# A change to a kernel

A Trainium2 kernel in Tile. Each change is traced through the code before it is run; then its result is given, and at the end why.

## The inputs

From the reference program:

~~~python
D_MODEL = 1024
BATCH = 1
SEQ = 512
DEPTH = 1
N_META = 16
HEAD_DIM = 64
SWA_Q_HEADS = D_MODEL // (2 * HEAD_DIM)
SWA_KV_HEADS = max(SWA_Q_HEADS // 4, 1)
SWA_GROUP = SWA_Q_HEADS // SWA_KV_HEADS
FOX_HEADS = D_MODEL // (2 * HEAD_DIM)
SWA_Q_W = SWA_Q_HEADS * HEAD_DIM
SWA_KV_W = SWA_KV_HEADS * HEAD_DIM
FOX_W = FOX_HEADS * HEAD_DIM
D_MIX = SWA_Q_W + FOX_W
OFF_QA = SWA_Q_W
OFF_KA = OFF_QA + SWA_KV_W
OFF_VA = OFF_KA + SWA_KV_W
OFF_QB = OFF_VA + FOX_W
OFF_KB = OFF_QB + FOX_W
OFF_VB = OFF_KB + FOX_W
D_PROJ = OFF_VB + FOX_HEADS
WINDOW = 128
BLOCK = 128
N_BUCKETS = 32
MAX_DISTANCE = 128
D_FF = -(-8 * D_MODEL // (3 * 256)) * 256
EPS = 1e-6
NEG_INF = -1e30
DEPTH_2 = 2
CONF_WIDTH = 512
CONF_KERNEL = 31
SC_WIDTH = 512
SC_KERNEL = 3
MLA_HEADS = 8
QK_NOPE = 64
QK_ROPE = 32
V_HEAD = 64
Q_LORA = 384
KV_LORA = 256
MLA_WIDTH = MLA_HEADS * V_HEAD
ROPE_THETA = 10000.0
Q_BLOCK = 128
N_BRANCH = 3
LN_EPS = 1e-5
RMS_EPS = 1e-6
ADA_SCALE = 0.5
def setup_inputs(seed=0):
    out = dict(first_inputs(seed))
    for name, value in second_inputs(seed + 1).items():
        if name != "x":
            out[name + "_2"] = value
    return out
def setup_inputs(seed=0):
    import zlib
    import numpy as np
    out = dict(_drawn_inputs(seed))
    spreads = {}
    factors = {'sinks': 8.0,
     'b_ada_2': 4.742,
     'conv_a_w_2': 3.335,
     'conv_a_b_2': 8.0,
     'ln_a_g_2': 8.0,
     'ln_a_b_2': 8.0,
     'w_a_out_2': 3.112,
     'q_norm_g_2': 8.0,
     'kv_norm_g_2': 8.0,
     'w_uq_2': 8.0,
     'w_ukv_2': 5.327,
     'w_c_out_2': 5.282}
    for name, (base, spread) in spreads.items():
        noise = np.random.default_rng([zlib.crc32(name.encode()), seed]).standard_normal(out[name].shape)
        drawn = base * np.exp(spread * noise) if base else spread * noise
        out[name] = __import__('jax').numpy.asarray(drawn.astype(out[name].dtype))
    for name, factor in factors.items():
        out[name] = (out[name] * factor).astype(out[name].dtype)
    return out
~~~

## The kernel

This version passes the check below. Parts that the changes do not touch are left out, as marked.

~~~python
from contextlib import ExitStack
import numpy as np
import concourse.bass as bass
import concourse.tile as tile
from concourse import mybir
from concourse._compat import with_exitstack
F32 = mybir.dt.float32
F32R = mybir.dt.float32r
BF16 = mybir.dt.bfloat16
I32 = mybir.dt.int32
AF = mybir.ActivationFunctionType
ALU = mybir.AluOpType
AX = mybir.AxisListType
PSUM = bass.MemoryType.PSUM
DRAM = bass.MemoryType.DRAM
P = 128
D = 1024
S = 512
NM = 16
L = S + NM
NB = S // P
KD = D // P
DFF = 2816
KF = DFF // P
SL = 544
WC = 1040
BIG = 1e30
# ... lines 28 to 33 stand in the diff
        ep = lambda **k: ctx.enter_context(tc.tile_pool(**k))
        self.const = ep(name="const", bufs=1)
        self.wp = ep(name="wp", bufs=3)
        self.rowp = ep(name="rowp", bufs=3)
        self.ap = ep(name="ap", bufs=57)
        self.lp = ep(name="lp", bufs=3)
        self.tp = ep(name="tp", bufs=2)
        self.fp = ep(name="fp", bufs=4)
        self.qp = ep(name="qp", bufs=2)
        self.smp = ep(name="smp", bufs=32)
        self.mmp = ep(name="mmp", bufs=4, space=PSUM)
        self.spp = ep(name="spp", bufs=3, space=PSUM)
        self.pvp = ep(name="pvp", bufs=1, space=PSUM)
        self.dram = ep(name="dram", bufs=1, space=DRAM)
        self.n = 0
        self.bg = []
        self.rate = 0
        self.ahead = AHEAD
# ... lines 52 to 54 left out
    def slab(self, dt=F32, name="a"):
        return self.ap.tile([P, SL], dt, tag="a", name=self.nm(name))
    def tmp(self, dt=F32, name="f"):
        return self.fp.tile([P, SL], dt, tag="f", name=self.nm(name))
    def lrow(self, dt=F32, name="L"):
        return self.lp.tile([P, 2 * SL], dt, tag="L", name=self.nm(name))
    def ptile(self, name="pT"):
        return self.tp.tile([P, 512], F32, tag="pT", name=self.nm(name))
    def quarter(self, name):
        return self.qp.tile([P, P], F32, tag=name, name=self.nm(name))
    def junk(self, n=512):
        return self.qp.tile([P, 512], BF16, tag="junk", name=self.nm("junk"))[:, :n]
    def row(self, name="row"):
        return self.rowp.tile([P, D], F32, tag="row", name=self.nm(name))
    def small(self, n=8, dt=F32, name="sm"):
        return self.smp.tile([P, 8], dt, tag="sm", name=self.nm(name))[:, :n]
    def mm(self, name="mm"):
        return self.mmp.tile([P, 512], F32, tag="mm", name=self.nm(name))
    def sps(self, name="s"):
        return self.spp.tile([P, 512], F32, tag="s", name=self.nm(name))
    def pvs(self, name="pv"):
        return self.pvp.tile([P, 512], F32, tag="pv", name=self.nm(name))
    def cst(self, shape, dt=F32, name="c"):
        return self.const.tile(shape, dt, tag=self.nm(name), name=self.nm(name))
    def mm3(self, ps, w, x, start, stop):
        (wh, wl), (xh, xl) = w, x
        mm = self.nc.tensor.matmul
        mm(ps, lhsT=wh, rhs=xh, start=start, stop=False)
        mm(ps, lhsT=wh, rhs=xl, start=False, stop=False)
        mm(ps, lhsT=wl, rhs=xh, start=False, stop=stop)
    def wload(self, parts, n):
        nc = self.nc
        with self.tc.high_priority(offset=self.ahead):
            raw = self.wp.tile([P, WC], F32, tag="raw", name=self.nm("raw"))
            for dst, src in parts:
                nc.sync.dma_start(dst(raw), src)
            hi = self.wp.tile([P, WC], F32R, tag="hi", name=self.nm("whi"))
            lo = self.wp.tile([P, WC], F32R, tag="lo", name=self.nm("wlo"))
            nc.scalar.copy(hi[:, :n], raw[:, :n])
            nc.vector.tensor_tensor(lo[:, :n], raw[:, :n], hi[:, :n].bitcast(F32), op=ALU.subtract)
        return hi, lo
    def wrows(self, src):
# ... lines 97 to 103 stand in the diff
                h, l = self.slab(F32R, "wrh")[:, :512], self.slab(F32R, "wrl")[:, :512]
                nc.scalar.copy(h, raw[:, sl])
                nc.vector.tensor_tensor(l, raw[:, sl], h.bitcast(F32), op=ALU.subtract)
                hi.append(h)
                lo.append(l)
        return hi, lo
    def wcols(self, w, c0, n, kt=KD):
        hi, lo = self.wload(
            [(lambda r: r[:, :kt * n].rearrange("p (k c) -> p k c", k=kt),
# ... lines 113 to 118 stand in the diff
            nc.scalar.copy(hi, src)
            nc.vector.tensor_tensor(lo, src, hi.bitcast(F32), op=ALU.subtract)
        else:
            nc.scalar.activation(hi, src, AF.Copy, scale=scale)
            nc.vector.scalar_tensor_tensor(lo, src, scale, hi.bitcast(F32), op0=ALU.mult, op1=ALU.subtract)
    def rsqrt(self, v, n):
        nc = self.nc
        ts, stt = nc.vector.tensor_scalar, nc.vector.scalar_tensor_tensor
        q = v.shape[0]
# ... lines 128 to 131 left out
        for _ in range(3):
# ... lines 133 to 145 left out
    def bcast_row(self, dst, src, parts=P, eng=None):
# ... lines 147 to 149 left out
        for _ in range(k):
            if self.bg:
                self.bg.pop(0)()
    def pipeline(self, first, second, fillers, lead=1):
        n, credit, fillers = len(first), 0.0, list(fillers)
        rate = len(fillers) / (n + lead)
        for i in range(n + lead):
            if i < n:
                first[i]()
            if i >= lead:
                second[i - lead]()
            credit += rate
            while credit >= 1.0 and fillers:
                fillers.pop(0)()
                credit -= 1.0
        for f in fillers:
            f()
# ... lines 167 to 177 left out
        self.ident = self.cst([P, P], F32, "ident")
# ... lines 179 to 182 left out
        raw = self.lrow(F32, "vrows")
# ... lines 184 to 194 left out
        self.identb = self.cst([P, P], BF16, "idb")
        self.maskb = self.cst([P, P], BF16, "mkb")
# ... lines 197 to 199 left out
        ps = self.pvs("vps")
# ... lines 201 to 205 left out
    def squares(self, src, a, b, dve=False):
# ... lines 207 to 215 left out
        s2 = self.small(2, F32, "s2")
# ... lines 217 to 220 left out
        hi = [self.slab(F32R, "hnh") for _ in range(KD)]
        lo = [self.slab(F32R, "hnl") for _ in range(KD)]
        self.hn = list(zip(hi, lo))
# ... lines 224 to 246 left out
        ps = self.pvs("mT")
# ... lines 248 to 251 left out
        nc.vector.tensor_tensor(mt, km(ps), self.g_mix.unsqueeze(2).to_broadcast([P, KD, NM]), op=ALU.mult)
# ... lines 253 to 260 left out
        self.hnm = []
        for half in range(2):
# ... lines 263 to 269 left out
    def swa_bias(self):
# ... lines 271 to 285 left out
        quad = lambda a, n, c: bass.AP(Ed.tensor, Ed.offset + a, [[1, P], [L, n], [1, c]])
        Hm = self.quarter("pm")
        nc.sync.dma_start(Hm.rearrange("p (h m) -> p h m", h=8), quad(384, 8, NM))
        pm = self.pvs("Jm")
        nc.tensor.matmul(pm[:, :P], lhsT=self.anti, rhs=Hm, start=True, stop=True)
        self.bias = []
        for g in range(4):
            H = self.slab(F32, "hank")[:, :512]
            nc.sync.dma_start(H.rearrange("p (h k) -> p h k", h=2), quad(2 * g * L, 2, 256))
            ps = self.sps("J")
# ... lines 296 to 302 stand in the diff
                nc.scalar.copy(B[:, 288:416], w[:, P:])
                self.bias.append(B)
    def hnr(self, k, a, b):
        return self.hn[k][0][:, a:b], self.hn[k][1][:, a:b]
    HALVES = ((0, 272), (272, 528))
    def k_half(self, h):
        (a, b), w = self.HALVES[h], self.wk
        for k in range(KD):
            self.mm3(self.kps[h][:, :b - a], (w[0][:, k], w[1][:, k]), self.hnr(k, a, b), k == 0, k == KD - 1)
    def q_load(self, i):
        w_in = self.t["w_in"][0]
# ... lines 314 to 336 left out
        for ps, (a, b) in zip(kps, self.HALVES):
            nc.scalar.copy(kf[:, a:b], ps[:, :b - a])
        self.ka = []
# ... lines 340 to 348 left out
        self.qa = [self.q_out(ps) for ps in qps]
        for i in (2, 3):
            self.qa.append(self.proj_q(*self.q_load(i)))
    def proj_q(self, hi, lo):
        ps = self.mm("q")
        for k in range(KD):
            self.mm3(ps, (hi[:, k], lo[:, k]), self.hnr(k, NM, L), k == 0, k == KD - 1)
        return self.q_out(ps)
    def q_out(self, ps):
        qh, ql = self.slab(F32R, "qh"), self.slab(F32R, "ql")
        self.split(qh[:, :512], ql[:, :512], ps, scale=-0.125)
        return qh, ql
    def proj_v(self):
        nc, t = self.nc, self.t
        w_in = t["w_in"][0]
        self.vb = [self.slab(F32, "vb") for _ in range(NB)]
# ... lines 365 to 375 stand in the diff
                if half == 0:
                    parts = [((lambda r, v=v: v(r)[:, :, :P]), src(640, P)),
                             ((lambda r, v=v: v(r)[:, :, P:324]), src(1792, 196))]
                else:
                    parts = [((lambda r, v=v: v(r)), src(1988, 324))]
# ... lines 381 to 415 stand in the diff
        fv = lambda z: z[:, :40].rearrange("p (b h) -> p b h", b=5)
        bf = self.small(8, F32, "bf")
        self.bcast_row(bf, t["b_forget"][0])
        f, a = fv(self.quarter("pm")), fv(self.quarter("pm"))
        nc.vector.tensor_tensor(f, fl, bf.unsqueeze(1).to_broadcast([P, 5, 8]), op=ALU.add)
        nc.vector.scalar_tensor_tensor(a, f, -1.0, f, op0=ALU.mult, op1=ALU.max)
        nc.scalar.activation(a, a, AF.Exp, scale=-1.0)
        nc.scalar.activation(a, a, AF.Ln, bias=1.0)
        ls = fv(self.quarter("pmT"))
        nc.vector.scalar_tensor_tensor(ls, f, 0.0, a, op0=ALU.min, op1=ALU.subtract)
        self.ls = ls
    def forget_sums(self):
        nc, ls = self.nc, self.ls
        cum = self.slab(F32, "cum")
        ps = self.mm("cumm")
        nc.tensor.matmul(ps[:8, :NM], lhsT=ls[:NM, 4], rhs=self.tri[:NM, :NM], start=True, stop=True)
        nc.vector.tensor_copy(cum[:8, :NM], ps[:8, :NM])
        ps = self.mm("cum")
        for b in range(NB):
            o = ps[:8, b * P:(b + 1) * P]
            nc.tensor.matmul(o, lhsT=ls[:NM, 4], rhs=self.ones[:NM], start=True, stop=False)
            for j in range(b):
# ... lines 438 to 473 stand in the diff
        self.nc.scalar.activation(Lg, Lg, AF.Exp, scale=-1.0, bias=mn, accum_out=den)
    def swa(self, mix, fillers):
        nc = self.nc
        st = {}
        def first(b, half):
            n = 144 if b == 0 else 272
            if half == 0:
                st[b, "pm"] = self.quarter("pm")
            kh, kl = self.ka[b]
            pa = slice(64 * half, 64 * half + 64)
            tk = slice(b * P, (b + 1) * P)
            Lt = self.lrow().rearrange("p (i k) -> p i k", i=4)
            mn = self.small(8, F32, "mn")
            for i in range(4):
                h = i + 4 * half
                qh, ql = self.qa[i]
# ... lines 490 to 493 left out
                bias = self.bias[h][:, 272:416] if b == 0 else self.bias[h][:, :272]
# ... lines 495 to 502 left out
            nc.vector.tensor_tensor(st[b, "pm"].rearrange("p (i h m) -> p i h m", i=4, h=2)[:, :, half], Lt[:, :, :NM],
                                    rd.unsqueeze(2).to_broadcast([P, 4, NM]), op=ALU.mult)
# ... lines 505 to 507 left out
        def second(b, half):
            if half == 0:
                st[b, "pv"] = self.pvs()
            pv, pr = st[b, "pv"], st.pop((b, half))
            npc = 1 if b == 0 else 2
            for j in range(npc):
                tp = self.sps("pT")
                for i in range(4):
                    nc.tensor.transpose(tp[:, i * P:(i + 1) * P], pr[:, i, NM + j * P:NM + (j + 1) * P], self.ident)
                pT = self.ptile()
                nc.scalar.copy(pT, tp)
                vt = b - npc + 1 + j
                nc.tensor.matmul(pv[64 * half:64 * half + 64, :], lhsT=self.va[:, vt * P + 64 * half:vt * P + 64 * half + 64],
                                 rhs=pT, start=(j == 0), stop=False)
            if half == 1:
                self.meta_pv(pv, st.pop((b, "pm")), self.vmA)
                mix[b] = self.mix_split(pv)
        g = [(b, half) for b in range(NB) for half in range(2)]
        self.pipeline([lambda a=a: first(*a) for a in g], [lambda a=a: second(*a) for a in g], fillers)
    def meta_pv(self, pv, pm, vm):
        nc = self.nc
        tp = self.sps("pTm")
        nc.tensor.transpose(tp[:, :P], pm, self.ident)
        pT = self.quarter("pmT")
        nc.scalar.copy(pT, tp[:, :P])
        for i in range(4):
            nc.tensor.matmul(pv[:, i * P:(i + 1) * P], lhsT=vm[:, i * P:(i + 1) * P], rhs=pT, start=False, stop=(i == 3))
    def mix_split(self, pv):
# ... lines 536 to 582 stand in the diff
                for j in range(b + 1):
                    nc.tensor.transpose(tp[:, j * P:(j + 1) * P], Lt[:, half, NM + j * P:NM + (j + 1) * P], self.ident)
                pT.append(self.ptile())
                nc.scalar.copy(pT[half][:, :n], tp[:, :n])
# ... lines 587 to 599 stand in the diff
        def prod(k, b, w):
            xh, xl = acts(k, b)
            for c in range(2):
                o = ps[b][c]
                nc.tensor.matmul(o, lhsT=xh, rhs=w[0][c], start=(k == 0), stop=False)
                nc.tensor.matmul(o, lhsT=xh, rhs=w[1][c], start=False, stop=False)
                nc.tensor.matmul(o, lhsT=xl, rhs=w[0][c], start=False, stop=(k == kt - 1))
        def step(k):
            if k == 0:
                for n, b in enumerate(blocks):
                    ps[b] = (banks[2 * n]("y"), banks[2 * n + 1]("y"))
# ... lines 611 to 613 left out
        def last(b):
# ... lines 615 to 625 left out
        hi, lo = self.wload(parts, D)
        return tuple([z[:, c * 512:(c + 1) * 512] for c in range(2)] for z in (hi, lo))
    def add_rms(self, x, g, p0, p1):
        nc = self.nc
        s2 = self.small(2, F32, "s2")
# ... lines 631 to 635 left out
        for c, p in enumerate((p0, p1)):
            sl = slice(c * 512, (c + 1) * 512)
# ... lines 638 to 640 left out
    def to_feat(self, rows, hi, lo, c0, scale, bank, bias=None):
# ... lines 642 to 644 left out
        for kk in range(0, KD, g):
# ... lines 646 to 650 left out
            for u in range(g):
# ... lines 652 to 655 left out
                if bias is None:
                    nc.scalar.activation(h, src, AF.Identity, scale=s, bias=0.0)
                    todo.append(lambda l=l, src=src, s=s, h=h: nc.vector.scalar_tensor_tensor(
                        l, src, s, h.bitcast(F32), op0=ALU.mult, op1=ALU.subtract))
                else:
                    v = self.tmp(name="uv")[:, :w]
                    nc.vector.tensor_scalar(v, src, s, bias[:, k:k + 1], op0=ALU.mult, op1=ALU.add)
                    nc.scalar.copy(h, v)
                    todo.append(lambda l=l, v=v, h=h: nc.vector.tensor_tensor(l, v, h.bitcast(F32), op=ALU.subtract))
            for f in todo:
                f()
    def first_block(self, finish):
        nc, t = self.nc, self.t
        self.setup()
# ... lines 670 to 682 stand in the diff
        w_out = t["w_out"][0]
# ... lines 684 to 691 stand in the diff
                                    for h in range(2)])
            return self.stream([((lambda r: r[:, :D]), w_out[k * P:(k + 1) * P, :])])
        def post(b, p0, p1):
            h = self.row("h")
            nc.sync.dma_start(h, t["x"][0, b * P:(b + 1) * P, :])
            self.add_rms(h, gpost, p0, p1)
            nc.sync.dma_start(h_d[b * P:(b + 1) * P, :], h)
            ss = self.small(1, F32, "ss")
            self.sumsq(h, ss)
            r = self.rms_cols(ss, 1, D, 1e-6)
            nc.vector.tensor_scalar(h, h, r, None, op0=ALU.mult)
            rows[b] = h
# ... lines 704 to 726 stand in the diff
        act = []
        def prod(w, c0, n, ps):
            wh, wl = w
            for k in range(KD):
                self.mm3(ps[:, c0:c0 + n], (wh[:, k], wl[:, k]), (hh[k][:, c0:c0 + n], hl[k][:, c0:c0 + n]), k == 0, k == KD - 1)
        def fin(pg, pu):
            if len(act) >= KF - 3:
                z = self.lrow(F32R, "fhl")
                a = z[:, :S], z[:, SL:SL + S]
            else:
                a = self.slab(F32R, "fh")[:, :S], self.slab(F32R, "fl")[:, :S]
            s = self.tmp(name="silu")[:, :S]
            nc.scalar.activation(s, pg, AF.Silu)
            nc.vector.tensor_tensor(s, s, pu, op=ALU.mult)
            self.split(*a, s)
# ... lines 742 to 764 stand in the diff
        self.step(len(self.bg))
        self.hn2 = hh = hl = None
        gpost = self.lp_rows(t["ln_post_ffn"][0])
        rows = {}
        def post(b, p0, p1):
            h = self.row("hr")
            nc.sync.dma_start(h, h_d[b * P:(b + 1) * P, :])
            self.add_rms(h, gpost, p0, p1)
            rows[b] = h
        acts = lambda k, b: tuple(z[:, b * P:(b + 1) * P] for z in act[k])
        wrow = lambda k: self.stream([((lambda r: r[:, :D]), wdn[k * P:(k + 1) * P, :])])
        pa = self.tokmm(acts, wrow, KF, (0, 1), post, [self.mm] * 4)
        pb = self.tokmm(acts, wrow, KF, (2, 3), post, [self.sps] * 3 + [self.pvs], tail=3)
        for s in pa:
            s()
        finish((0, 1), rows, self.mm)
        for s in pb[:-2]:
# ... lines 782 to 788 stand in the diff
        g = [self.ptile("bc") for _ in range(2)]
        for c in range(2):
            self.bcast_row(g[c], src[c * 512:(c + 1) * 512])
        return g
    def rope_tables(self):
# ... lines 794 to 798 left out
        ang, k, r = (self.slab(F32, "ang")[:, :S] for _ in range(3))
# ... lines 800 to 802 left out
        c1 = 6.28125
# ... lines 804 to 807 left out
        for dst, turn, off in ((self.cos, 0.25, np.pi / 2), (self.sin, 0.0, 0.0)):
# ... lines 809 to 822 left out
        for src, r0, n, w in ((t["conv_a_w_2"][l], 0, 31, 512), (t["conv_b_w_2"][l], 31, 3, 512),
                              (t["conv_a_b_2"][l:l + 1], 34, 1, 512), (t["ln_a_g_2"][l:l + 1], 35, 1, 512),
                              (t["ln_a_b_2"][l:l + 1], 36, 1, 512), (t["q_norm_g_2"][l:l + 1], 37, 1, 384),
                              (t["kv_norm_g_2"][l:l + 1], 38, 1, 256)):
            nc.sync.dma_start(r[r0:r0 + n, :w], src)
        ps = self.pvs("lc")
# ... lines 829 to 850 left out
        st = {}
# ... lines 852 to 859 left out
        def fin(third):
            acc = st.pop(third)
            if third < 2:
                ps = self.pvs("adac")
                for k in range(KD):
                    nc.tensor.matmul(ps[:, k:k + 1], lhsT=acc[:, k * P:(k + 1) * P], rhs=self.ones[:, 0:1], start=True, stop=True)
                nc.vector.tensor_scalar(cols[:, third], ps[:, :KD], float(third), None, op0=ALU.add)
            else:
                g = self.row("grow")
                for h in range(2):
                    ps = self.pvs("adag")
                    nc.tensor.matmul(ps, lhsT=self.ones, rhs=acc[:, h * 512:(h + 1) * 512], start=True, stop=True)
                    nc.scalar.copy(g[0:1, h * 512:(h + 1) * 512], ps[0:1])
                nc.sync.dma_start(gd, g[0:1, :])
# ... lines 874 to 889 left out
        ps = self.sps("spread")
# ... lines 891 to 893 left out
    def proj(self, w, c0=0, n=S, m=P, ps=None):
        wh, wl = w
        if ps is None:
            ps = self.mm("pj")
        uh, ul = self.u
        o = ps[:m, c0:c0 + n]
        for k in range(KD):
            self.mm3(o, (wh[:, k], wl[:, k]), (uh[k][:, c0:c0 + n], ul[k][:, c0:c0 + n]), k == 0, k == KD - 1)
        self.step(self.rate)
        return ps
    def tanh_half(self, src, name="th"):
        o = self.tmp(name=name)[:, :src.shape[-1]]
        self.nc.scalar.activation(o, src, AF.Tanh, scale=0.5)
        return o
    def lat_load(self, w_in, i):
        if i < 5:
            return self.wcols(w_in, 3584 + i * P, P)
        v = lambda z: z[:, :KD * 96].rearrange("p (k c) -> p k c", k=KD)
# ... lines 912 to 921 stand in the diff
        nc, t = self.nc, self.t
        stt, tt, ts = nc.vector.scalar_tensor_tensor, nc.vector.tensor_tensor, nc.vector.tensor_scalar
        w_in = t["w_in_2"][l]
        lc = self.lcol[l]
        self.rate = 0
        for w, ps in zip(self.lat_w, self.lat):
# ... lines 928 to 935 stand in the diff
            s = self.slab(F32, "lsq")[:, :S]
            nc.scalar.copy(r, lat[i])
            nc.scalar.activation(s, lat[i], AF.Square)
            raw.append(r)
            sq.append(s)
        kh, kl = self.rope(lat[5], self.slab(F32R, "krh"), self.slab(F32R, "krl"))
        lat = None
# ... lines 943 to 963 left out
        ql = kvl = None
        for c in range(4):
            p2 = self.proj(self.wcols(w_in, 512 + c * P, P))
            if c == 0:
                ql, kvl = lat_stats()
                raw, sq = [], []
# ... lines 970 to 990 left out
        K = []
# ... lines 992 to 1068 left out
        fill = []
# ... lines 1070 to 1113 left out
        ps = self.pvs("lm")
# ... lines 1115 to 1129 left out
        ps = self.pvs("lv")
# ... lines 1131 to 1156 left out
        rows = {}
        gb = []
        def post(b, p0, p1):
            xr = self.row("xr")
            nc.sync.dma_start(xr, xd[b * P:(b + 1) * P, :])
            st = self.smp.tile([P, 2, 6], F32, tag="bn", bufs=2, name=self.nm("bn"))
            for c, p in enumerate((p0, p1)):
                sl = slice(c * 512, (c + 1) * 512)
# ... lines 1165 to 1172 left out
            for c in range(2):
                sl = slice(c * 512, (c + 1) * 512)
                stt(xr[:, sl], xr[:, sl], mv[:, 0:1], gb[1][c], op0=ALU.subtract, op1=ALU.mult)
            r = self.rsqrt(v, 1)
            for c in range(2):
                sl = slice(c * 512, (c + 1) * 512)
                stt(xr[:, sl], xr[:, sl], r, gb[2][c], op0=ALU.mult, op1=ALU.add)
            rows[b] = xr
        def wrow(k):
# ... lines 1182 to 1184 left out
        acts = lambda k, b: tuple(z[:, b * P:(b + 1) * P] for z in mh[k])
        p0 = self.tokmm(acts, wrow, KD, (0, 1), post, [self.sps] * 3 + [self.pvs])
        for j in range(KD):
# ... lines 1188 to 1195 left out
            mh.append((hi, lo))
            m[j] = ga[j] = None
            if j:
                p0.pop(0)()
        p0.pop(0)()
        m = ga = af = None
        for src in (self.adav[l][2][0], t["ln_g_2"][l], t["ln_b_2"][l]):
            g = [self.slab(F32, "bc")[:, :512] for _ in range(2)]
            for c in range(2):
                self.bcast_row(g[c], src[c * 512:(c + 1) * 512])
# ... lines 1206 to 1221 stand in the diff
        o = self.slab(F32R, "oh"), self.slab(F32R, "ol")
        for z in o:
            nc.gpsimd.memset(z[:32, :S].bitcast(F32), 0.0)
# ... lines 1225 to 1227 left out
    def rope_sum(self, ps):
        nc = self.nc
        a, b = self.tmp(name="ra"), self.tmp(name="rb")
# ... lines 1231 to 1239 left out
    def mla(self, Q, K, V, cg, oc, fillers):
        nc = self.nc
        st = {}
        def first(i, b):
            n = (b + 1) * P
            tk = slice(b * P, n)
            Lt = self.lrow().rearrange("p (h k) -> p h k", h=2)
            mn = self.small(4, F32, "mn")
# ... lines 1248 to 1263 left out
        def second(i, b):
            n = (b + 1) * P
            tk = slice(b * P, n)
            if b == 0:
                st[i] = self.pvs()
            pv, Lt = st[i], st.pop((i, b))
            pT = []
            for half in range(2):
                tp = self.sps("pT")
# ... lines 1273 to 1281 left out
            if b == NB - 1:
# ... lines 1283 to 1288 left out
                K[i] = None
        u = [(i, b) for i in range(4) for b in range(NB)]
        self.pipeline([lambda a=a: first(*a) for a in u], [lambda a=a: second(*a) for a in u], fillers)
@with_exitstack
def body(ctx, tc, t, out):
    K = Kern(ctx, tc, t, out)
    nc = tc.nc
    K.adav, K.lcol = {}, {}
    xd = [K.dram.tile([S, D], F32, name=f"x_d{l}") for l in range(2)]
    us = {}
# ... lines 1299 to 1305 stand in the diff
                us[l] = [K.slab(F32R, "uh") for _ in range(KD)], [K.slab(F32R, "ul") for _ in range(KD)]
            K.to_feat([rows.pop(b) for b in blocks], *us[l], blocks[0] * P, K.adav[l][1], bank, K.adav[l][0])
        return finish
    def leave(blocks, rows, bank):
        for b in blocks or ():
            nc.sync.dma_start(out[0, b * P:(b + 1) * P, :], rows.pop(b))
    K.first_block(enter(0))
    for l in range(2):
        us[l] = None
        K.layer(l, leave if l else enter(1), xd[l])
def constants():
# ... lines 1317 to 1326 left out
    def bucket(n):
        n = np.maximum(n, 0).astype(np.int32)
        nf = np.maximum(n, 1).astype(np.float32)
        big = 16 + (np.log(nf / np.float32(16)) / np.float32(np.log(128 / 16)) * np.float32(16)).astype(np.int32)
        return np.where(n < 16, n, np.minimum(big, 31))
# ... lines 1332 to 1334 left out
    ok = dm >= 0
    oh[bucket(dm)[ok], 384 + np.arange(144)[ok]] = 1.0
    mbd = (np.arange(512)[None, :] // 64 == i[:, None] // 16).astype(np.float32)
# ... lines 1338 to 1343 stand in the diff
         "conv_a_b_2", "ln_a_g_2", "ln_a_b_2", "w_a_out_2", "conv_b_w_2", "w_b_out_2", "q_norm_g_2", "kv_norm_g_2",
         "w_uq_2", "w_ukv_2", "w_c_out_2", "w_o_2", "ln_g_2", "ln_b_2"]
def kernel(**inputs):
# ... lines 1347 to 1350 left out
    feed = {n: np.ascontiguousarray(inputs[n]) for n in NAMES}
# ... lines 1352 to 1360 left out
~~~

## The check

Each version is built for the chip and then run in the instruction-level simulator with its race detector on. The run must end, and the outputs must be finite and agree with the reference within bounds. A version can fail by a data race, a semaphore race, a deadlock, NaN or inf, wrong values, a read of memory that it has not written, or a refusal by the build. The simulator fills memory that was never written with NaN and refuses most reads of bytes that still belong to an earlier tile. Tile gives a tile its slot at its first write; tiles of one tag take their slots in the order in which the code first writes them, while other ready work may be reordered; a deadlock over slots is found when the kernel is built.

## Change 1, to the kernel above

~~~diff
--- before.py
+++ after.py
@@ -28,6 +28,11 @@
 AHEAD = 100
 RATE_A = 2
 RATE_M = 3
+class Cols:
+    def __init__(self, parts):
+        self.parts = [z.rearrange("p (k c) -> p k c", k=4) for z in parts]
+    def __getitem__(self, key):
+        return self.parts[key[1] // 4][:, key[1] % 4]
 class Kern:
     def __init__(self, ctx, tc, t, out):
         self.tc, self.nc, self.t, self.out = tc, tc.nc, t, out
@@ -97,7 +102,8 @@
         nc = self.nc
         with self.tc.high_priority(offset=self.ahead):
             raw = self.wp.tile([P, WC], F32, tag="raw", name=self.nm("raw"))
-            nc.sync.dma_start(raw[:, :D], src)
+            dst = raw[:, :D]
+            nc.sync.dma_start(dst.rearrange("p (k c) -> p k c", k=KD) if len(src.shape) == 3 else dst, src)
             hi, lo = [], []
             for c in range(2):
                 sl = slice(c * 512, (c + 1) * 512)
@@ -113,6 +119,9 @@
               w[:, c0:c0 + n].rearrange("(k p) c -> p k c", p=P))], kt * n)
         v = lambda z: z[:, :kt * n].rearrange("p (k c) -> p k c", k=kt)
         return v(hi), v(lo)
+    def wkeep(self, w, c0):
+        hi, lo = self.wrows(w[:, c0:c0 + P].rearrange("(k p) c -> p k c", p=P))
+        return Cols(hi), Cols(lo)
     def split(self, hi, lo, src, scale=None):
         nc = self.nc
         if scale is None:
@@ -296,7 +305,9 @@
             nc.tensor.matmul(ps, lhsT=self.anti, rhs=H, start=True, stop=True)
             for h in (2 * g, 2 * g + 1):
                 w = ps[:, (h % 2) * 256:(h % 2 + 1) * 256]
-                B = self.slab(F32, "bias")
+                if h % 2 == 0:
+                    two = self.row("bias") if h < 6 else self.lrow(F32, "bias")
+                B = two[:, (h % 2) * 416:(h % 2) * 416 + 416]
                 nc.vector.tensor_scalar(B[:, :NM], self.ones[:, :NM], r31[:, h:h + 1], -1.0, op0=ALU.mult, op1=ALU.mult)
                 nc.scalar.copy(B[:, NM:272], w)
                 nc.scalar.copy(B[:, 272:288], pm[:, h * NM:(h + 1) * NM])
@@ -365,11 +376,13 @@
         self.va = self.slab(F32, "va")
         self.vmF, self.vmA = self.slab(F32, "vmF"), self.slab(F32, "vmA")
         self.meta_rep()
-        mbd = self.slab(F32, "mbd")
-        nc.sync.dma_start(mbd[:, :512], t["mbd"])
+        mbA, mbF = self.slab(F32, "mbd"), self.slab(F32, "mbd")
+        nc.sync.dma_start(mbA[:, :512], t["mbd"][:, :512])
+        nc.sync.dma_start(mbF[:, :512], t["mbd"][:, 512:])
         fl = self.cst([P, 5, 8], F32, "fl")
-        for half in range(2):
-            ws = []
+        ws = {}
+        def load(half):
+            ws[half] = []
             for k0, kn in ((0, 3), (3, 3), (6, 2)):
                 v = lambda r, kn=kn: r[:, :kn * 324].rearrange("p (k c) -> p k c", k=kn)
                 src = lambda c0, n: w_in[k0 * P:(k0 + kn) * P, c0:c0 + n].rearrange("(k p) c -> p k c", p=P)
@@ -381,35 +394,40 @@
                 hi, lo = self.wload(parts, kn * 324)
                 hv, lv = v(hi), v(lo)
                 for kk in range(kn):
-                    ws.append((hv[:, kk], lv[:, kk]))
-            for tb in range(5):
-                ps = self.mm("v")
-                for k in range(KD):
-                    if tb < 4:
-                        xh, xl = self.hnr(k, NM + tb * P, NM + (tb + 1) * P)
-                    else:
-                        xh, xl = (z[:, (k % 4) * P:(k % 4 + 1) * P] for z in self.hnm[k // 4])
-                    wh, wl = ws[k]
-                    o = ps[:, :324]
-                    nc.tensor.matmul(o, lhsT=xh, rhs=wh, start=(k == 0), stop=False)
-                    nc.tensor.matmul(o, lhsT=xh, rhs=wl, start=False, stop=False)
-                    nc.tensor.matmul(o, lhsT=xl, rhs=wh, start=False, stop=(k == KD - 1))
-                if half == 0:
-                    if tb < 4:
-                        nc.scalar.copy(self.va[:, tb * P:(tb + 1) * P], ps[:, :P])
-                        nc.scalar.copy(self.vb[tb][:, :196], ps[:, P:324])
-                    else:
-                        nc.vector.tensor_tensor(self.vmA[:, :512].rearrange("p (i c) -> p i c", i=4),
-                                                ps[:, :P].unsqueeze(1).to_broadcast([P, 4, P]),
-                                                mbd[:, :512].rearrange("p (i c) -> p i c", i=4), op=ALU.mult)
-                        nc.vector.tensor_tensor(self.vmF[:, :196], ps[:, P:324], mbd[:, :196], op=ALU.mult)
+                    ws[half].append((hv[:, kk], lv[:, kk]))
+        def prod(half, tb):
+            if half not in ws:
+                load(half)
+            ps = self.mm("v")
+            for k in range(KD):
+                if tb < 4:
+                    xh, xl = self.hnr(k, NM + tb * P, NM + (tb + 1) * P)
                 else:
-                    nc.scalar.copy(fl[:, tb], ps[:, 316:324])
-                    if tb < 4:
-                        nc.scalar.copy(self.vb[tb][:, 196:512], ps[:, :316])
-                    else:
-                        nc.vector.tensor_tensor(self.vmF[:, 196:512], ps[:, :316], mbd[:, 196:512], op=ALU.mult)
+                    xh, xl = (z[:, (k % 4) * P:(k % 4 + 1) * P] for z in self.hnm[k // 4])
+                wh, wl = ws[half][k]
+                o = ps[:, :324]
+                nc.tensor.matmul(o, lhsT=xh, rhs=wh, start=(k == 0), stop=False)
+                nc.tensor.matmul(o, lhsT=xh, rhs=wl, start=False, stop=False)
+                nc.tensor.matmul(o, lhsT=xl, rhs=wh, start=False, stop=(k == KD - 1))
+            if half == 0:
+                if tb < 4:
+                    nc.scalar.copy(self.va[:, tb * P:(tb + 1) * P], ps[:, :P])
+                    nc.scalar.copy(self.vb[tb][:, :196], ps[:, P:324])
+                else:
+                    nc.vector.tensor_tensor(self.vmA[:, :512].rearrange("p (i c) -> p i c", i=4),
+                                            ps[:, :P].unsqueeze(1).to_broadcast([P, 4, P]),
+                                            mbA[:, :512].rearrange("p (i c) -> p i c", i=4), op=ALU.mult)
+                    nc.vector.tensor_tensor(self.vmF[:, :196], ps[:, P:324], mbF[:, :196], op=ALU.mult)
+            else:
+                nc.scalar.copy(fl[:, tb], ps[:, 316:324])
+                if tb < 4:
+                    nc.scalar.copy(self.vb[tb][:, 196:512], ps[:, :316])
+                else:
+                    nc.vector.tensor_tensor(self.vmF[:, 196:512], ps[:, :316], mbF[:, 196:512], op=ALU.mult)
         self.fl = fl
+        for tb in range(5):
+            prod(0, tb)
+        return [lambda tb=tb: prod(1, tb) for tb in range(5)]
     def forget(self):
         nc, t = self.nc, self.t
         fl = self.fl
@@ -438,36 +456,37 @@
                 nc.tensor.matmul(o, lhsT=ls[:, j], rhs=self.ones, start=False, stop=False)
             nc.tensor.matmul(o, lhsT=ls[:, b], rhs=self.tri, start=False, stop=True)
         nc.vector.tensor_copy(cum[:8, NM:L], ps[:8])
-        self.cum = cum
-    def forget_rows(self):
-        nc, cum = self.nc, self.cum
-        chi, clo = self.slab(F32R, "chi"), self.slab(F32R, "clo")
-        nc.vector.tensor_copy(chi[:8, :L], cum[:8, :L])
-        nc.vector.tensor_tensor(clo[:8, :L], cum[:8, :L], chi[:8, :L].bitcast(F32), op=ALU.subtract)
-        sel = self.slab(F32R, "sel"), self.slab(F32R, "sel")
-        for i in range(2):
-            nc.vector.tensor_copy(sel[i][:8, :512].rearrange("p (h c) -> p h c", h=4),
-                                  self.ident[:8, 4 * i:4 * i + 4].unsqueeze(2).to_broadcast([8, 4, P]))
-        self.cb = []
-        for h in range(8):
-            c = self.slab(F32, "cb")
-            s = sel[h // 4][:8, (h % 4) * P:(h % 4 + 1) * P]
+        x = self.xcum = self.slab(F32R, "xcum")
+        nc.gpsimd.memset(x[:40, :L].bitcast(F32), 0.0)
+        nc.vector.tensor_copy(x[:8, :L], cum[:8, :L])
+        nc.vector.tensor_tensor(x[32:40, :L], cum[:8, :L], x[:8, :L].bitcast(F32), op=ALU.subtract)
+        self.cb = [None] * 8
+    def forget_rows(self, i):
+        nc = self.nc
+        sel = self.tmp(F32R, "sel")
+        s3 = sel[:, :256].rearrange("p (h c) -> p h c", h=2)
+        nc.gpsimd.memset(sel[:40, :256].bitcast(F32), 0.0)
+        for p0 in (0, 32):
+            nc.gpsimd.tensor_copy(s3[p0:p0 + 8], self.ident[p0:p0 + 8, p0 + 2 * i:p0 + 2 * i + 2].unsqueeze(2).to_broadcast([8, 2, P]))
+        for h in range(2):
+            c = self.cb[2 * i + h] = self.slab(F32, "cb")
             for z in range(2):
                 ps = self.mm("cb")
                 sl = slice(z * 264, (z + 1) * 264)
-                nc.tensor.matmul(ps[:, :264], lhsT=s, rhs=chi[:8, sl], start=True, stop=False)
-                nc.tensor.matmul(ps[:, :264], lhsT=s, rhs=clo[:8, sl], start=False, stop=True)
+                nc.tensor.matmul(ps[:, :264], lhsT=sel[:40, h * P:(h + 1) * P], rhs=self.xcum[:40, sl], start=True, stop=True)
                 nc.scalar.copy(c[:, sl], ps[:, :264])
-            self.cb.append(c)
     def fox_k(self, i):
-        wh, wl = self.wcols(self.t["w_in"][0], 1280 + i * P, P)
-        kh, kl = self.slab(F32R, "kh"), self.slab(F32R, "kl")
-        for a, b in self.HALVES:
+        st = {}
+        def half(a, b):
+            if a == 0:
+                st["w"] = self.wcols(self.t["w_in"][0], 1280 + i * P, P)
+                self.kb.append((self.slab(F32R, "kh"), self.slab(F32R, "kl")))
+            (wh, wl), (kh, kl) = st["w"], self.kb[i]
             ps = self.mm("kb")
             for k in range(KD):
                 self.mm3(ps[:, :b - a], (wh[:, k], wl[:, k]), self.hnr(k, a, b), k == 0, k == KD - 1)
             self.split(kh[:, a:b], kl[:, a:b], ps[:, :b - a])
-        self.kb.append((kh, kl))
+        return [lambda a=a, b=b: half(a, b) for a, b in self.HALVES]
     def fox_q(self, i):
         self.qb.append(self.proj_q(*self.wcols(self.t["w_in"][0], 768 + i * P, P)))
     def probs(self, Lg, mn, den):
@@ -536,47 +555,51 @@
         hi, lo = self.slab(F32R, "mxh"), self.slab(F32R, "mxl")
         self.split(hi[:, :512], lo[:, :512], pv)
         return hi, lo
-    def fox(self, blocks, mix, fillers):
+    def fox(self, mix, fillers):
         nc = self.nc
         st = {}
-        def first(b, i):
+        def first(i, b):
             n = NM + (b + 1) * P
-            if i == 0:
-                st[b, "pm"] = self.quarter("pm")
+            if b == 0:
+                st[i, "pm"] = self.quarter("pm")
             cuts = [(0, n)] if n <= 512 else [(0, 264), (264, n)]
             (qh, ql), (kh, kl) = self.qb[i], self.kb[i]
             tk = slice(b * P, (b + 1) * P)
             Lt = self.lrow().rearrange("p (i k) -> p i k", i=2)
             mn = self.small(8, F32, "mn")
-            for half in range(2):
-                h = 2 * i + half
-                pa = slice(64 * half, 64 * half + 64)
-                Lg = Lt[:, half, :n]
-                for ci, (c0, c1) in enumerate(cuts):
-                    ps = self.sps("s")
-                    o = ps[:, :c1 - c0]
-                    last = ci == len(cuts) - 1
-                    nc.tensor.matmul(o, lhsT=qh[pa, tk], rhs=kh[pa, c0:c1], start=True, stop=False)
-                    nc.tensor.matmul(o, lhsT=qh[pa, tk], rhs=kl[pa, c0:c1], start=False, stop=False)
-                    nc.tensor.matmul(o, lhsT=ql[pa, tk], rhs=kh[pa, c0:c1], start=False, stop=not last)
+            pa = [slice(64 * half, 64 * half + 64) for half in range(2)]
+            for ci, (c0, c1) in enumerate(cuts):
+                last = ci == len(cuts) - 1
+                ps = [self.sps("s") for _ in range(2)]
+                for q, k, end in ((qh, kh, False), (qh, kl, False), (ql, kh, not last)):
+                    for half in range(2):
+                        nc.tensor.matmul(ps[half][:, :c1 - c0], lhsT=q[pa[half], tk], rhs=k[pa[half], c0:c1], start=(q is qh and k is kh), stop=end)
+                for half in range(2):
                     if last:
-                        nc.tensor.matmul(ps[:, c1 - c0 - P:c1 - c0], lhsT=self.identb, rhs=self.maskb, start=False, stop=True)
-                    nc.vector.tensor_tensor_reduce(Lg[:, c0:c1], o, self.cb[h][:, c0:c1], 1.0,
+                        nc.tensor.matmul(ps[half][:, c1 - c0 - P:c1 - c0], lhsT=self.identb, rhs=self.maskb, start=False, stop=True)
+                    nc.vector.tensor_tensor_reduce(Lt[:, half, c0:c1], ps[half][:, :c1 - c0], self.cb[2 * i + half][:, c0:c1], 1.0,
                                                    BIG if ci == 0 else mn[:, 4 + half:5 + half], ALU.add, ALU.min,
                                                    mn[:, half:half + 1] if last else mn[:, 4 + half:5 + half])
-                self.probs(Lg, mn[:, half:half + 1], mn[:, 2 + half:3 + half])
+            for half in range(2):
+                self.probs(Lt[:, half, :n], mn[:, half:half + 1], mn[:, 2 + half:3 + half])
             rd = self.small(2, F32, "rd")
             nc.vector.reciprocal(rd, mn[:, 2:4])
-            nc.vector.tensor_tensor(st[b, "pm"][:, 32 * i:32 * i + 32].rearrange("p (h m) -> p h m", h=2), Lt[:, :, :NM],
+            nc.vector.tensor_tensor(st[i, "pm"][:, 32 * b:32 * b + 32].rearrange("p (h m) -> p h m", h=2), Lt[:, :, :NM],
                                     rd.unsqueeze(2).to_broadcast([P, 2, NM]), op=ALU.mult)
             for half in range(2):
                 nc.vector.tensor_scalar(Lt[:, half, NM:n], Lt[:, half, NM:n], rd[:, half:half + 1], None, op0=ALU.mult)
-            st[b, i] = Lt
-        def second(b, i):
-            if i == 0:
-                st[b, "pv"] = self.pvs()
-            pv, Lt = st[b, "pv"], st.pop((b, i))
+            st[i, b] = Lt
+        def second(i, b):
+            if b == 0:
+                st[i, "pv"] = self.pvs()
+            pv, Lt = st[i, "pv"], st.pop((i, b))
             n = (b + 1) * P
+            tk = slice(b * P, n)
+            if b == NB - 1:
+                tp = self.sps("pTm")
+                nc.tensor.transpose(tp[:, :P], st.pop((i, "pm")), self.ident)
+                pmT = self.quarter("pmT")
+                nc.scalar.copy(pmT, tp[:, :P])
             pT = []
             for half in range(2):
                 tp = self.sps("pT")
@@ -587,13 +610,21 @@
             for j in range(b + 1):
                 for half in range(2):
                     h = 2 * i + half
-                    nc.tensor.matmul(pv[64 * half:64 * half + 64, i * P:(i + 1) * P], lhsT=self.vb[j][:, h * 64:(h + 1) * 64],
-                                     rhs=pT[half][:, j * P:(j + 1) * P], start=(i == 0 and j == 0), stop=False)
-            if i == 3:
-                self.meta_pv(pv, st.pop((b, "pm")), self.vmF)
-                mix[b] = self.mix_split(pv)
-        u = [(b, i) for b in blocks for i in range(4)]
-        self.pipeline([lambda a=a: first(*a) for a in u], [lambda a=a: second(*a) for a in u], fillers)
+                    nc.tensor.matmul(pv[64 * half:64 * half + 64, tk], lhsT=self.vb[j][:, h * 64:(h + 1) * 64],
+                                     rhs=pT[half][:, j * P:(j + 1) * P], start=(b == 0), stop=False)
+            if b == NB - 1:
+                for c in range(NB):
+                    nc.tensor.matmul(pv[:, c * P:(c + 1) * P], lhsT=self.vmF[32 * c:32 * c + 32, i * P:(i + 1) * P],
+                                     rhs=pmT[32 * c:32 * c + 32, :], start=False, stop=(c == NB - 1))
+                mix.append(self.mix_split(pv))
+        u = [(i, b) for i in range(4) for b in range(NB)]
+        for s in range(len(u) + 1):
+            if s < len(u):
+                first(*u[s])
+            if s:
+                second(*u[s - 1])
+            for f in fillers.get(s, ()):
+                f()
     def tokmm(self, acts, wrow, kt, blocks, post, banks, tail=0):
         nc = self.nc
         ps, ws = {}, []
@@ -670,13 +701,14 @@
         self.start()
         self.proj_swa()
         self.swa_bias()
-        self.proj_v()
-        self.forget()
-        mixA, mixF = {}, {}
+        fill = self.proj_v()
+        mixA, mixF = {}, []
         self.kb, self.qb = [], []
-        k, q = ([lambda i=i, f=f: f(i) for i in range(4)] for f in (self.fox_k, self.fox_q))
-        self.swa(mixA, [k[0], self.forget_sums, k[1], self.forget_rows, k[2], k[3], q[0], q[1], q[2]])
-        self.bias = self.qa = self.ka = None
+        k = [self.fox_k(i) for i in range(4)]
+        q = [lambda i=i: self.fox_q(i) for i in range(4)]
+        r = [lambda i=i: self.forget_rows(i) for i in range(4)]
+        self.swa(mixA, fill + [self.forget, *k[0], self.forget_sums, q[0], r[0], *k[1], q[1]])
+        self.bias = self.qa = self.ka = self.hnm = None
         gpost = self.slab(F32, "gpm"), self.slab(F32, "gpm")
         for c in range(2):
             self.bcast_row(gpost[c][:, :512], t["ln_post_mix"][0, c * 512:(c + 1) * 512])
@@ -684,8 +716,8 @@
         h_d = self.dram.tile([S, D], F32, name="h_d")
         rows = {}
         def acts(k, b):
-            m = mixA[b] if k < 4 else mixF[b]
-            return tuple(z[:, (k % 4) * P:(k % 4 + 1) * P] for z in m)
+            m, c = (mixA[b], k) if k < 4 else (mixF[k - 4], b)
+            return tuple(z[:, c * P:(c + 1) * P] for z in m)
         def wrow(k):
             if k < 4:
                 return self.stream([((lambda r, h=h: r[64 * h:64 * h + 64, :D]), w_out[(k + 4 * h) * 64:(k + 4 * h + 1) * 64, :])
@@ -704,23 +736,19 @@
         def feat(blocks, bank):
             self.to_feat([rows.pop(b) for b in blocks], *self.hn2, blocks[0] * P, self.g_ffn, bank)
         pa = self.tokmm(acts, wrow, KD, (0, 1), post, [self.mm] * 4)
-        p2 = self.tokmm(acts, wrow, KD, (2,), post, [self.mm] * 2)
-        p3 = self.tokmm(acts, wrow, KD, (3,), post, [self.mm] * 2)
-        self.fox((0, 1), mixF, [q[3]] + pa[:4])
-        self.hn = self.hnm = None
-        self.rope_tables()
+        pb = self.tokmm(acts, wrow, KD, (2, 3), post, [self.sps] * 3 + [self.pvs], tail=3)
+        self.fox(mixF, {0: [r[1], k[2][0]], 1: [k[2][1]], 2: [q[2]], 4: [r[2], k[3][0]], 5: [k[3][1]], 6: [q[3]], 7: [r[3]],
+                        8: pa[:1], 9: pa[1:2], 10: pa[2:3], 11: pa[3:4], 13: pa[4:5], 14: pa[5:6], 15: pa[6:7]})
+        self.hn = None
         self.hn2 = [self.slab(F32R, "h2h") for _ in range(KD)], [self.slab(F32R, "h2l") for _ in range(KD)]
-        self.fox((2,), mixF, pa[4:] + [lambda: feat((0, 1), self.mm)] + p2[:4])
-        self.fox((3,), mixF, p2[4:])
-        feat((2,), self.sps)
-        for s in p3[:-1]:
+        for s in pa[7:]:
             s()
+        for s in pb[:3]:
+            s()
+        feat((0, 1), self.mm)
         self.kb = self.qb = self.cb = self.vb = None
-        def rest():
-            p3[-1]()
-            feat((3,), self.mm)
-        self.ffn(h_d, finish, rest)
-    def ffn(self, h_d, finish, second_half):
+        self.ffn(h_d, finish, pb[3:], feat)
+    def ffn(self, h_d, finish, before, feat):
         nc, t = self.nc, self.t
         wgu, wdn = t["w_gate_up"][0], t["w_down"][0]
         hh, hl = self.hn2
@@ -742,23 +770,28 @@
             act.append(a)
         def load(i):
             return self.wcols(wgu, (i % 2) * DFF + (i // 2) * P, P)
-        ws = [load(i) for i in range(3)]
-        pss = [self.sps("gu") for _ in range(3)]
+        ws = [self.wkeep(wgu, (i % 2) * DFF + (i // 2) * P) for i in range(4)]
+        for s in before[:-2]:
+            s()
+        feat((2,), self.sps)
+        before[-2]()
+        pss = [self.mm("gu") for _ in range(4)]
         for w, ps in zip(ws, pss):
             prod(w, 0, 256, ps)
-        second_half()
-        for w, ps in zip(ws, pss):
-            prod(w, 256, 256, ps)
-        fin(pss[0], pss[1])
+        before[-1]()
+        feat((3,), self.sps)
+        for i in range(4):
+            prod(ws[i], 256, 256, pss[i])
+            if i % 2:
+                fin(pss[i - 1], pss[i])
+        self.rope_tables()
         self.c_act()
         for l in range(2):
             self.lcol[l] = self.layer_consts(l)
             self.ada(l)
-        for f in range(1, KF):
-            pg = pss[2] if f == 1 else self.mm("gu")
-            if f > 1:
-                prod(load(2 * f), 0, S, pg)
-            pu = self.mm("gu")
+        for f in range(2, KF):
+            pg, pu = self.mm("gu"), self.mm("gu")
+            prod(load(2 * f), 0, S, pg)
             prod(load(2 * f + 1), 0, S, pu)
             fin(pg, pu)
             self.step(4)
@@ -782,7 +815,7 @@
             s()
         finish((2,), rows, self.mm)
         pb[-2]()
-        finish(None, rows, None)
+        finish(None, rows, ([self.mm] * 4 + [self.sps], self.sps))
         pb[-1]()
         finish((3,), rows, self.sps)
     def lp_rows(self, src):
@@ -912,10 +945,12 @@
         return tuple(v(z) for z in self.wload(
             [((lambda r, i=i: v(r)[:, :, 32 * i:32 * i + 32]),
               w_in[:, 4224:4256].rearrange("(k p) c -> p k c", p=P)) for i in range(3)], KD * 96))
-    def layer_begin(self, l, u):
+    def layer_begin(self, l, u, banks):
         self.u = u
-        self.lat_w = [self.lat_load(self.t["w_in_2"][l], i) for i in range(3)]
-        self.lat = [self.mm("lat") for _ in range(3)]
+        w_in = self.t["w_in_2"][l]
+        self.lat_w = [self.wkeep(w_in, 3584 + i * P) if i < 2 else self.lat_load(w_in, i) for i in range(5)]
+        self.lat = [b("lat") for b in banks[0]]
+        self.lat_bank = banks[1]
         for w, ps in zip(self.lat_w, self.lat):
             self.proj(w, 0, 256, P, ps)
     def layer(self, l, finish, xd):
@@ -928,8 +963,7 @@
             self.proj(w, 256, 256, P, ps)
         lat = self.lat
         self.lat = self.lat_w = None
-        for i in range(3, 6):
-            lat.append(self.proj(self.lat_load(w_in, i), m=96 if i == 5 else P, ps=self.sps("lat")))
+        lat.append(self.proj(self.lat_load(w_in, 5), m=96, ps=self.lat_bank("lat")))
         raw, sq = [], []
         for i in range(5):
             r = self.slab(F32, "latr")[:, :S]
@@ -1206,16 +1240,17 @@
             gb.append(g)
         for s in p0:
             s()
+        pb = self.tokmm(acts, wrow, KD, (2, 3), post, [self.mm] * 4, tail=3)
+        for s in pb[:3]:
+            s()
         finish((0, 1), rows, self.sps)
-        s2, s3 = (self.tokmm(acts, wrow, KD, (b,), post, [self.mm] * 2) for b in (2, 3))
-        for s in s2:
+        for s in pb[3:-2]:
             s()
         finish((2,), rows, self.sps)
-        for s in s3[:-1]:
-            s()
-        finish(None, rows, None)
-        s3[-1]()
-        finish((3,), rows, self.sps)
+        pb[-2]()
+        finish(None, rows, ([self.mm] * 2 + [self.sps] * 3, self.mm))
+        pb[-1]()
+        finish((3,), rows, self.mm)
     def nope(self, ps):
         nc = self.nc
         e = self.slab(F32R, "eh"), self.slab(F32R, "el")
@@ -1299,7 +1334,7 @@
     def enter(l):
         def finish(blocks, rows, bank):
             if blocks is None:
-                return K.layer_begin(l, us[l])
+                return K.layer_begin(l, us[l], bank)
             for b in blocks:
                 nc.sync.dma_start(xd[l][b * P:(b + 1) * P, :], rows[b])
             if blocks[0] == 0:
@@ -1338,6 +1373,8 @@
     rc = np.zeros((P, 2), np.float32)
     rc[:, 0] = (10000.0 ** (-np.arange(0, 32, 2) / 32)).astype(np.float32)[i % 16]
     rc[:, 1] = np.where(i % 32 < 16, -1.0, 1.0)
+    r = np.arange(512)[None, :] // 64
+    mbd = np.concatenate([mbd, (r % 2 == i[:, None] // 16 % 2).astype(np.float32)], 1)
     return {"cmat": cm, "ropec": rc, "onehot": oh, "mbd": mbd}
 NAMES = ["x", "meta_tokens", "rel_bias", "ln_pre_mix", "ln_post_mix", "ln_pre_ffn", "ln_post_ffn", "w_in", "b_forget",
          "sinks", "w_out", "w_gate_up", "w_down", "c_2", "positions_2", "w_ada_2", "b_ada_2", "w_in_2", "conv_a_w_2",
~~~

### Trace

1. The hunks, in order.
- `Cols`, `wrows`, `wkeep`: a [P, 8, 128] weight kept as two hi and two lo slabs (tag "a"), indexed by k.
- `swa_bias`: bias pairs move into "row" tiles (h<6) and one "L" tile.
- `proj_v`: two masks `mbA`, `mbF`; half 1 becomes five fillers.
- `forget_sums`, `forget_rows`: hi and lo stacked in `xcum` at partitions 0 and 32; `sel` (tag "f") built on GpSimd.
- `fox_k`: split into two halves.
- `fox`: loops over (i, b); two score banks; new `start`; the meta product uses four 32-row matmuls into `pv`.
- `first_block`, `ffn`, `layer_begin`, `layer`, `enter`: new order, PSUM bank assignments (mm 4, s 3, pv 1).
- `constants`: `mbd` widened to 1024 columns.

2. `wkeep`. `dst` is raw[:, :1024] as (k=8, c=128); half c holds k = 4c..4c+3. `w[:, k]` gives `parts[k//4][:, k%4]`: k=0 part 0 row 0, k=5 part 1 row 1, k=7 part 1 row 3. The indices match.

3. Bias tiles. Two widths of 416 make 832, inside 1024 and 1088. Three "row" tiles fill rowp's 3 slots until `swa` ends; the next printed `self.row` is in `post`, after `swa`. The "L" tile takes 1 of 3, leaving 2 for `Lt` with lead 1: first(s+1) and second(s) need exactly two. Setup's `vrows` lifetime is left out.

4. `proj_v` fillers. 12 fillers over 9 steps. `fl` is completed by the five `prod(1, tb)` before `self.forget`; `forget_sums` precedes `r[0]`. Does `swa` need half 1? It reads `va` and `vmA`, both written in half 0. `ws[1]` holds three hi/lo tiles, 3 of 3 slots; `k[0]`'s `wcols` comes after the last `prod(1, 4)`, so the slots free in order.

5. `xcum`. `memset(x[:40, :L])`, then rows 0-7 and 32-39 written. The subtract reads `cum[:8]` and `x[:8]`, both starting at partition 0, and writes at partition 32, a quadrant start. `sel` rows 0-7 and 32-39 take `ident[p0:p0+8, p0+2i:p0+2i+2]`: for i=3, p0=32, columns 38,39 select rows 38,39, which are lo of heads 6,7. Rows 8-31 are zero in both operands. One matmul over K=40 gives hi+lo. Whether the builder accepts a float32r operand partly written through a float32 bitcast is not printed; `nope` does the same kind of memset.

6. `fox.first`, score banks. Half 0 reads partitions 0-63, half 1 reads 64-127: different row tiles. Each has its own `self.sps("s")` tile, so two banks. The mask matmul uses all 128 rows into the bank its half wrote. Filler order: `cb[2i..]` for i=1 at s=0, i=2 at s=4, i=3 at s=7; `qb[2]` at s=2, `qb[3]` at s=6; first(i,0) runs at s=4i. All written first. With b=3 there are two cuts, four "s" tiles on 3 slots; each is released by a vector reduce already issued, no cycle.

7. `fox.second`, the `start` flag. The line is `start=(b == 0)`.
- b=0: j=0 only; half 0 starts on partitions 0-63, half 1 on 64-127. Different quadrants, each clears its own bits over the bank.
- b=1..3: columns b*128.. have cleared bits, j=0 overwrites, later j accumulate.
The Trainium skill's page "PSUM — Partial Sum Buffer" states this idiom works for groups in disjoint columns. The values come out right.

8. `fox.second`, the meta product at b=3. `pm[:, 32b + 16h + m]` is written by first(i,0..3), complete before second(i,3). After the transpose, `pmT` rows 32c..32c+31 belong to block c. `mbF` keeps row p where (col//64)%2 == p//16%2, so rows 32c..32c+15 feed half 0 and the next 16 feed half 1; this assumes `hnm` replicates the meta tokens every 16 rows, which is left out. The matmuls:
`matmul(pv[:, c*P:(c+1)*P], lhsT=self.vmF[32*c:32*c+32, ...], rhs=pmT[32*c:32*c+32, :])`.
- c=0: operands at partition 0, row tile 0, columns 0-127 of `pv`.
- c=1: partition 32, row tile 32, columns 128-255.
- c=2: row tile 64; c=3: row tile 96.
Are the starts legal? The Trainium skill's page "TensorE: Matmul & The Clock Gate" allows 0/32/64/96, with both operands equal. It also states that matmuls sliced at distinct 32-row groups run concurrently.
All four write one tile, `pv`, [128, 512] fp32, which is a single 2 KiB bank, on all 128 partitions, so every quadrant. The PSUM page states that different row tiles cannot write the same bank at once, that software must synchronise them, and that disjoint columns do not help. Is anything between them? The loop issues four matmuls back to back on TensorE; they touch disjoint columns, so no data dependency exists, and TensorE writes get queue order only, which does not cover row tiles. The old `meta_pv` used all 128 rows, one tile. This is a PSUM bank conflict, first at second(0,3), s=4, and on every i.

9. `acts`. `mixF[k-4]` column block b: `pv` for pair i is [features, tokens], matching w_out rows 512+128i. `pa[4]` (k=4) runs at s=13, `mixF[0]` appended at s=4; `pa[6]` at s=15 needs `mixF[2]`, appended at s=12. `pa` takes the four mm banks from s=8; the last other mm user is `r[3]` at s=7. The layout of `tokmm`'s step list is left out.

10. Later banks. `pb` holds s×3 and pv. `feat((2,), self.sps)` needs block 2's two s banks freed by its post; `pss` take mm×4 after `feat((0,1), self.mm)`. `layer_begin` takes five banks: mm×4 plus one s, while block 3 holds one s and pv; `finish((3,))` and `lat_bank` share the third s and the one that block 3's post frees. In `layer`, mm×2 plus s×3 while block 3 holds two mm; `finish((3,))` uses those once freed. `lat_w` uses three wp slots for i=2,3,4, with `lat_load(5)` after their second reads. The 57-slab peak cannot be formed from the printed lines; a slot deadlock there stays possible but unshown.

11. Forecast. No index or first-read fault appears in the printed lines. The slab count and the float32r writes in step 5 are possible build-time faults without evidence. The four row-tiled matmuls of step 8 write one bank with nothing ordering them, on every schedule. The version is expected to fail by that PSUM bank conflict, reported as a data race; a builder refusal of the same lines is the second possibility.

Verdict before the run: it fails with a data race (chance of passing: 14 in 100).

### Result

The version failed with a data race.

~~~text
PsumBankConflict: PSUM bank conflict (core 0): PE WRITE(pv_358_1807) and the earlier PE WRITE(pv_358_1807) both use PSUM bank 7, partitions 0-31, and nothing orders them: the earlier instruction is PE instruction #1021 and engine PE is only synchronized with PE instructions through #1005. PSUM collision: two Tensor Engine matmuls from different row tiles (stationary operands at SBUF partitions 0 and 32, tiling mode 32x128) write the same PSUM bank quadrant (partitions 0-127 and 0-127) without ordering. The PE array runs different row tiles of one tiling mode concurrently; on trn2 this is NRT error 1004 (PSUM_COLLISION) at 4 or more fp32 columns per matmul and silently wrong sums at 1-2 columns.
Prior Instruction I-2012 :  PE Matmult out=[dt.float32@pv_358_1807_set:[[512, 128], [1, 128]]] in=[dt.float32@pmT_397_1988_set:[[128, 32], [1, 128]], dt.float32@vmF_137_672_set:[[544, 32], [1, 128]]] start_tensor_calc=False stop_tensor_calc=False tile_size=(32, 128) tile_position=(0, 0) 
Current Instruction I-2013 :  PE Matmult out=[dt.float32@pv_358_1807_set+128:[[512, 128], [1, 128]]] in=[dt.float32@pmT_397_1988_set+4096:[[128, 32], [1, 128]], dt.float32@vmF_137_672_set+17408:[[544, 32], [1, 128]]] start_tensor_calc=False stop_tensor_calc=False tile_size=(32, 128) tile_position=(32, 0) 
~~~

## Trying a fix

Step 8 of the trace found this fault. `pv_358_1807` in bank 7 is its `pv`; I-2012 reads `pmT` and `vmF` rows 0-31 at tile_position (0, 0), I-2013 rows 32-63 at (32, 0), its c=0 and c=1. PE is ordered only through #1005, and the earlier write is #1021.

~~~diff
--- before.py
+++ after.py
@@ -599,6 +599,8 @@
                 tp = self.sps("pTm")
                 nc.tensor.transpose(tp[:, :P], st.pop((i, "pm")), self.ident)
-                pmT = self.quarter("pmT")
-                nc.scalar.copy(pmT, tp[:, :P])
+                pmT = self.tmp(F32, "pmT")[:, :512]
+                nc.gpsimd.memset(pmT, 0.0)
+                for c in range(NB):
+                    nc.scalar.copy(pmT[32 * c:32 * c + 32, c * P:(c + 1) * P], tp[32 * c:32 * c + 32, :P])
             pT = []
             for half in range(2):
@@ -614,7 +616,5 @@
                                      rhs=pT[half][:, j * P:(j + 1) * P], start=(b == 0), stop=False)
             if b == NB - 1:
-                for c in range(NB):
-                    nc.tensor.matmul(pv[:, c * P:(c + 1) * P], lhsT=self.vmF[32 * c:32 * c + 32, i * P:(i + 1) * P],
-                                     rhs=pmT[32 * c:32 * c + 32, :], start=False, stop=(c == NB - 1))
+                nc.tensor.matmul(pv, lhsT=self.vmF[:, i * P:(i + 1) * P], rhs=pmT, start=False, stop=True)
                 mix.append(self.mix_split(pv))
         u = [(i, b) for i in range(4) for b in range(NB)]
~~~

`pmT` becomes block diagonal: rows 32c to 32c+31 are nonzero only in column block c. One matmul over all 128 rows then adds the same four products, with no row tiles left on `pv`. The new tile takes one of four "f" slots and is freed by that matmul; no other "f" tile is needed before it, so a deadlock is unlikely. A later fault that the abort hid is the larger risk. Chance of passing: 77 in 100.

The patched version passed the check.

The patched version passes in the simulator and was not run on a chip. The patch cures the fault: it adds no wait between row tiles, since a single full-height matmul replaces them. It gives up the four 32-row products for one matmul mostly over zeros, plus, per pair, a memset and four copies in place of one. The run bears out that the extra "f" tile causes no deadlock. No second fault appeared.

## Why change 1 failed

The rule comes from the message and from the Trainium skill's page "PSUM — Partial Sum Buffer", which agree: different row tiles of one tiling mode may not write one bank × quadrant at the same time, and software must order them. Before the change, `meta_pv` kept these lines safe because its operands spanned all 128 rows.

A chip would be harmed too: at 128 fp32 columns per matmul, above the threshold of 4, that page gives error 1004 (not run on a chip).

The trace in hindsight. The forecast was right, and step 8 decided it. Step 4 miscounts: the list passed to `swa` has 14 fillers (five `prod(1, tb)`, `forget`, two of `k[0]`, `forget_sums`, `q[0]`, `r[0]`, two of `k[1]`, `q[1]`), not 12, though the order it argues from stands. The first run got past the build, which settles step 5's doubt on float32r tiles cleared through a float32 bitcast and step 10's doubt on the 57 slabs and slot deadlock. Step 8's assumption that `hnm` repeats the meta tokens every 16 rows rested on left-out lines; the patched version still gives each block its own 32 rows of `vmF`, so its pass supports the assumption in the simulator. Steps 3, 9 and 10 rested on unprinted parts of setup and `tokmm`.

To carry over. When a change slices a matmul's `lhsT` and `rhs` at different 32-partition starts, check whether those matmuls, in one tiling mode, write the same bank × quadrant with nothing that orders them: different row tiles of one tiling mode run concurrently, and disjoint columns of the same bank × quadrant do not keep them apart.
